# A change to a kernel

A Trainium2 kernel in Tile. Each change is traced through the code before it is run; then its result is given, and at the end why.

## The inputs

From the reference program:

~~~python
D_MODEL = 1024
BATCH = 1
SEQ = 256
DEPTH = 2
N_MEM = 256
N_A_LAYERS = DEPTH // 2
N_B_LAYERS = DEPTH - N_A_LAYERS
QBLOCK = 128
TOK_HEADS = 12
HEAD_DIM = 64
MEM_HEADS = 4
MEM_HEAD_DIM = 64
TOK_WIDTH = TOK_HEADS * HEAD_DIM
MEM_WIDTH = MEM_HEADS * MEM_HEAD_DIM
MIX_WIDTH = TOK_WIDTH + MEM_WIDTH
MLA_Q_RANK = 256
MLA_KV_RANK = 128
MLA_NOPE = 64
MLA_ROPE = 32
MLA_V = HEAD_DIM
ROPE_THETA = 10000.0
MLA_IN = MLA_Q_RANK + MLA_KV_RANK + MLA_ROPE + MEM_WIDTH
NSA_GROUPS = 2
NSA_HPG = TOK_HEADS // NSA_GROUPS
NSA_BRANCHES = 3
CMP_LEN = 32
CMP_STRIDE = 16
CMP_HIDDEN = 256
SEL_LEN = 64
SEL_TOPK = 16
WINDOW = 512
NSA_IN = TOK_WIDTH + TOK_HEADS * NSA_BRANCHES + MEM_WIDTH
NSA_KV = NSA_BRANCHES * 2 * NSA_GROUPS * HEAD_DIM
D_FF = 2816
DN_ALPHA = (2 * DEPTH) ** 0.25
DN_BETA = (8 * DEPTH) ** -0.25
LN_EPS = 1e-5
RMS_EPS = 1e-6
NEG = -1e30
FORCE_BONUS = 1e4
N_MIXERS = 2
N_A_LAYERS_2 = (DEPTH + N_MIXERS - 1) // N_MIXERS
N_B_LAYERS_2 = DEPTH // N_MIXERS
def setup_inputs(seed=0):
    out = dict(first_inputs(seed))
    for name, value in second_inputs(seed + 1).items():
        if name != "x":
            out[name + "_2"] = value
    return out
def setup_inputs(seed=0):
    import zlib
    import numpy as np
    out = dict(_drawn_inputs(seed))
    spreads = {}
    factors = {'mla_q_norm_g': 8.0,
     'mla_kv_norm_g': 8.0,
     'cmp_pos': 3.388,
     'cmp_b1': 8.0,
     'norm_g_2': 3.07,
     'hg_norm_g_2': 8.0,
     'lru_b_a_2': 50.492,
     'lru_b_x_2': 36.223,
     'final_g_2': 8.694,
     'lru_conv_b_2': 3.328}
    for name, (base, spread) in spreads.items():
        noise = np.random.default_rng([zlib.crc32(name.encode()), seed]).standard_normal(out[name].shape)
        drawn = base * np.exp(spread * noise) if base else spread * noise
        out[name] = __import__('jax').numpy.asarray(drawn.astype(out[name].dtype))
    for name, factor in factors.items():
        out[name] = (out[name] * factor).astype(out[name].dtype)
    return out
~~~

## The kernel

This version passes the check below. Parts that the changes do not touch are left out, as marked.

~~~python
import math
from collections import deque
from contextlib import ExitStack, contextmanager
import numpy as np
import concourse.bass as bass
import concourse.tile as tile
from concourse import mybir
F32 = mybir.dt.float32
F32R = mybir.dt.float32r
U32 = mybir.dt.uint32
AF = mybir.ActivationFunctionType
ALU = mybir.AluOpType
AX = mybir.AxisListType
PSUM = bass.MemoryType.PSUM
D = 1024
T = 256
KT = 8
NF = 22
ALPHA = float(4 ** 0.25)
BIG = 1e30
NEXP = 128
TOPK = 16
LEVELS = (1, 2, 4, 8, 16, 32, 64)
VEC_PARTS = (("ln_g", 48), ("ln_b", 48), ("mla_q_norm_g", 2), ("mla_kv_norm_g", 1), ("cmp_b1", 4),
# ... lines 25 to 27 left out
VEC_AT = {}
# ... lines 29 to 32 left out
VEC_N = _n
CST_PARTS = (("ident", 128), ("iota", 128), ("dist", 256), ("causal", 256), ("cos", 256), ("sin", 256),
             ("cbias", 360), ("cmask", 30), ("lev", 128 * 7))
CST_AT = {}
# ... lines 37 to 40 left out
CST_N = _n
def alibi_slopes(n):
    def pow2(k):
        start = 2.0 ** (-8.0 / k)
        return [start ** (i + 1) for i in range(k)]
    if math.log2(n).is_integer():
        s = pow2(n)
    else:
        c = 2 ** math.floor(math.log2(n))
        s = pow2(c) + pow2(2 * c)[0::2][: n - c]
    return [float(np.float32(x)) for x in s]
SLOPES = alibi_slopes(12)
def shape_constants():
    p = np.arange(128)
    c = np.zeros((128, CST_N), np.float32)
    def put(name, a):
        at, n = CST_AT[name]
        c[:, at:at + n] = np.asarray(a, np.float64).reshape(128, n).astype(np.float32)
    put("ident", np.eye(128))
    put("iota", np.tile(np.arange(128), (128, 1)))
# ... lines 61 to 88 left out
def col_tiles(w):
    k, n = w.shape
    return w.reshape(k // 128, 128, n // 128, 128).transpose(2, 1, 0, 3)
# ... lines 92 to 156 left out
class Kernel:
    def __init__(self, ctx, tc, A, out):
        self.tc, self.nc, self.A, self.out = tc, tc.nc, A, out
        nc = self.nc
        self.cp = ctx.enter_context(tc.tile_pool(name="cst", bufs=1))
        self.rawp = ctx.enter_context(tc.tile_pool(name="raw", bufs=3))
        self.hip = ctx.enter_context(tc.tile_pool(name="hi", bufs=3))
        self.pp = ctx.enter_context(tc.tile_pool(name="ps", bufs=4, space=PSUM))
# ... lines 165 to 170 left out
        self.X = self.cp.tile([128, KT, T], F32, name="X")
        self.XH = self.cp.tile([128, KT, T], F32R, name="XH")
        self.XL = self.cp.tile([128, KT, T], F32R, name="XL")
        nc.sync.dma_start(self.X, A["xT"])
        self.VEC = self.cp.tile([128, VEC_N], F32, name="VEC")
        nc.sync.dma_start(self.VEC, A["vec"])
        self.MOD = self.cp.tile([128, 2, 48], F32, name="MOD")
# ... lines 178 to 182 left out
    def const_tile(self, name, shape, v, pool=None):
        t = (pool or self.cp).tile(shape, F32, name=name)
        self.nc.vector.memset(t, v)
        return t
    def load_const(self, name, pool=None):
        at, n = CST_AT[name]
        t = (pool or self.cp).tile([128, n], F32, name="c_" + name)
        self.nc.sync.dma_start(t, self.A["cst"][:, at:at + n])
        return t
    def vec(self, name, i, n=1):
        at = VEC_AT[name] + i
        return self.VEC[:, at:at + n]
    def ps(self, tag="mm"):
        return self.pp.tile([128, 512], F32, name="ps_" + tag, tag=tag, bufs=4)
    def lo_engine(self):
        e = self.lo_pat[self.lo_n % len(self.lo_pat)]
        self.lo_n += 1
        return self.nc.vector if e == "V" else self.nc.gpsimd
    def split(self, src, hi, lo, eng=None):
        e = self.hi_pat[self.hi_n % len(self.hi_pat)]
        self.hi_n += 1
        if e == "V":
            self.nc.vector.tensor_copy(hi, src)
        else:
            self.nc.scalar.activation(hi, src, AF.Copy)
        (eng or self.lo_engine()).tensor_tensor(lo, src, hi, op=ALU.subtract)
    @staticmethod
    def shaped(t, shape):
        t = t[:, :int(np.prod(shape))]
        names = "abcd"[:len(shape)]
        if len(shape) == 1:
            return t
        return t.rearrange(f"p ({' '.join(names)}) -> p {' '.join(names)}", **dict(zip(names[1:], shape[1:])))
    def slot(self, kind):
        s = self.seq[kind]
        p = s[self.seq_n[kind] % len(s)]
        self.seq_n[kind] += 1
        return p
    @contextmanager
    def stream(self, raw, hi):
        with self.tc.tile_pool(name="xraw", bufs=raw) as r, self.tc.tile_pool(name="xhi", bufs=hi) as h:
            self.seq = {"raw": [self.rawp] * 3 + [r] * raw, "hi": [self.hip] * 3 + [h] * hi}
            self.seq_n = {"raw": 0, "hi": 0}
            yield
        self.seq = {"raw": [self.rawp], "hi": [self.hip]}
    def wload(self, src, shape, pool=None):
        r = self.shaped((pool or self.slot("raw")).tile([128, 1024], F32, name="raw", tag="raw"), shape)
        self.nc.sync.dma_start(r, src)
        return r
    def wsplit(self, src, shape):
        raw = self.wload(src, shape)
        p = self.slot("hi")
        hi = self.shaped(p.tile([128, 1024], F32R, name="hi", tag="hi"), shape)
        lo = self.shaped(p.tile([128, 1024], F32R, name="lo", tag="lo"), shape)
        self.split(raw, hi, lo)
        return hi, lo
    def mm3(self, out, w, x, first, last):
        mm = self.nc.tensor.matmul
        mm(out, w[0], x[0], start=first, stop=False)
        mm(out, w[0], x[1], start=False, stop=False)
        mm(out, w[1], x[0], start=False, stop=last)
    def linear(self, out, wsrc, kt, xin, chunk=8):
        k0 = 0
        while k0 < kt:
            n = min(chunk, kt - k0)
            hi, lo = self.wsplit(wsrc[:, k0:k0 + n, :], (n, 128))
            for k in range(n):
                kk = k0 + k
                self.mm3(out, (hi[:, k], lo[:, k]), (xin[0][:, kk], xin[1][:, kk]), kk == 0, kk == kt - 1)
            k0 += n
    @property
    def xin(self):
        return (self.XH, self.XL)
    def fill(self, n=1):
        for _ in range(n):
            if self.fills:
                self.fills.popleft()()
    def drain_fills(self):
        while self.fills:
            self.fills.popleft()()
    def split_x(self):
        for k in range(KT):
            self.split(self.X[:, k], self.XH[:, k], self.XL[:, k])
    def rstd(self, pool, var, eps):
        nc = self.nc
        sd = pool.tile([128, T], F32, name="sd", tag="sd", bufs=1)
        nc.scalar.activation(sd, var, AF.Sqrt, bias=eps)
        r = pool.tile([128, T], F32, name="rs", tag="rs", bufs=1)
        nc.vector.reciprocal(r, sd)
        return r
    def resid_sum(self, pool, k, ps):
        nc = self.nc
        X = self.X
        nc.vector.scalar_tensor_tensor(X[:, k], X[:, k], ALPHA, ps, op0=ALU.mult, op1=ALU.add)
        if k == 0:
            self.S = pool.tile([128, T], F32, name="S", tag="S", bufs=1)
        elif k == 1:
            nc.vector.tensor_add(self.S, X[:, 0], X[:, 1])
        else:
            nc.vector.tensor_add(self.S, self.S, X[:, k])
    def layer_norm(self, pool, l, n, split=True):
        nc, X = self.nc, self.X
        mu = self.ps("ax")[:, :T]
        nc.tensor.matmul(mu, self.ONED, self.S, start=True, stop=True)
        var = self.ps("ax")[:, :T]
        for q in range(4):
            xs = X[:, 2 * q:2 * q + 2]
            nc.vector.tensor_sub(xs, xs, mu[:, None, :].to_broadcast([128, 2, T]))
            sq = pool.tile([128, 2, T], F32, name="sq", tag="sq", bufs=2)
# ... lines 292 to 303 left out
    def ffn(self, l, i, split=True):
        nc, tc = self.nc, self.tc
        li = 2 * l + i
        with tc.tile_pool(name="ffn", bufs=2) as pool, self.stream(5, 4):
            AH = pool.tile([128, NF, T], F32R, name="AH", bufs=1)
            AL = pool.tile([128, NF, T], F32R, name="AL", bufs=1)
            for j in range(NF):
# ... lines 311 to 313 left out
                sg = pool.tile([128, T], F32, name="sg")
                nc.scalar.activation(sg, p[:, :T], AF.Silu)
                act = pool.tile([128, T], F32, name="act")
# ... lines 317 to 325 left out
    def softmax(self, pool, sc, bias, scale, n, gate=None):
        nc = self.nc
        z = pool.tile([128, T], F32, name="z", tag="z", bufs=3)
        st = pool.tile([128, 4], F32, name="st", tag="st", bufs=4)
        nc.vector.tensor_tensor_reduce(z[:, :n], sc, bias, -scale, 3e38, op0=ALU.add, op1=ALU.min,
                                       accum_out=st[:, 0:1])
        P = pool.tile([128, T], F32, name="P", tag="P", bufs=3)
        nc.scalar.activation(P[:, :n], z[:, :n], AF.Exp, scale=-1.0, bias=st[:, 0:1], accum_out=st[:, 1:2])
        nc.vector.tensor_scalar(st[:, 1:2], st[:, 1:2], 1e-30, None, op0=ALU.max)
        nc.vector.reciprocal(st[:, 2:3], st[:, 1:2])
        if gate is None:
# ... lines 337 to 340 left out
    def causal_pt(self, pool, score, bias, scale, gates):
        nc = self.nc
        pt = self.ps("ax")
        for a in range(2):
# ... lines 345 to 347 left out
            P = self.softmax(pool, sc[:, :n], bias[:, T - n:], scale, n, gates[a])
            for b in range(a + 1):
                dst = pt[:, 256:384] if b == 1 else pt[:, a * 128:(a + 1) * 128]
                nc.tensor.transpose(dst, P[:, b * 128:(b + 1) * 128], self.ident)
        PT = pool.tile([128, 384], F32, name="PT", tag="PT", bufs=4)
        nc.scalar.activation(PT, pt[:, :384], AF.Copy)
        return PT
    def mem_kv(self, pool, l):
        nc = self.nc
        km = pool.tile([128, 2, T], F32, name=f"km{l}", bufs=1)
        vm = pool.tile([128, 2, T], F32, name=f"vm{l}", bufs=1)
        def kpart(j):
            p = self.ps("ax")
            self.linear(p[:, :T], self.A["memk"][l, j], KT, self.mem)
            nc.scalar.activation(km[:, j], p[:, :T], AF.Copy)
# ... lines 363 to 380 left out
    def mem_attention(self, pool, l, qm, mixout):
        nc = self.nc
        km, vm = self.memkv[l]
        for h in range(4):
# ... lines 385 to 389 left out
            for a in range(2):
                sc = self.ps("mm")
                nc.tensor.matmul(sc[:, :T], qm[bs, i, a * 128:a * 128 + 128], km[bs, i], start=True, stop=True)
                P = self.softmax(pool, sc[:, :T], self.zero[:, :T], 0.125, T)
# ... lines 394 to 396 left out
            PT = pool.tile([128, 512], F32, name="PM", tag="PM", bufs=2)
# ... lines 398 to 403 left out
    def split_ps(self, p, hi, lo):
        self.nc.scalar.activation(hi, p, AF.Copy)
        self.nc.vector.tensor_tensor(lo, p, hi, op=ALU.subtract)
    def out_proj(self, pool, l, mix):
        for k in range(KT):
            p = self.ps()
            self.linear(p[:, :T], self.A["wout"][l, k], KT, mix)
            self.resid_sum(pool, k, p[:, :T])
        self.layer_norm(pool, l, 1)
    def rms_lat(self, pool, src, gains, n, ones, name):
        nc = self.nc
        ms = self.ps("ax")[:, :T]
        for i in range(n):
            sq = pool.tile([128, T], F32, name="sql", tag="sql", bufs=2)
# ... lines 418 to 420 left out
        nh = pool.tile([128, n, T], F32R, name=name + "h", bufs=1)
        nl = pool.tile([128, n, T], F32R, name=name + "l", bufs=1)
# ... lines 423 to 426 left out
    def rotate(self, pool, ps, out):
        nc = self.nc
        t = pool.tile([128, T], F32, name="rt", tag="rt", bufs=2)
        nc.vector.tensor_tensor(t, ps[:, T:], self.sin, op=ALU.mult)
        nc.vector.tensor_tensor(out, ps[:, :T], self.cos, op=ALU.mult)
        nc.gpsimd.tensor_tensor(out, out, t, op=ALU.add)
    def mla(self, l):
        nc, tc, A = self.nc, self.tc, self.A
        with tc.tile_pool(name="mla", bufs=1) as pool, self.stream(2, 2):
# ... lines 436 to 440 left out
            ckv = pool.tile([128, 1, T], F32, name="ckv")
            cq = pool.tile([128, 2, T], F32, name="cq")
            qm = pool.tile([128, 2, T], F32, name="qm")
            kr = pool.tile([128, T], F32, name="kr")
# ... lines 445 to 462 left out
            kn = pool.tile([128, 6, T], F32, name="kn")
            v = pool.tile([128, 2, 768], F32, name="v")
# ... lines 465 to 484 left out
            qn = pool.tile([128, 6, T], F32, name="qn")
            qr = pool.tile([128, 3, T], F32, name="qr")
# ... lines 487 to 499 left out
            mixh = pool.tile([128, KT, T], F32R, name="mixh")
            mixl = pool.tile([128, KT, T], F32R, name="mixl")
            for h in range(12):
                i, b, r = h // 2, 64 * (h % 2), 32 * (h % 4)
                bs, rs = slice(b, b + 64), slice(r, r + 32)
                def score(out, a, n):
                    ts = slice(a * 128, a * 128 + 128)
                    nc.tensor.matmul(out, qn[bs, i, ts], kn[bs, i, :n], start=True, stop=False)
                    nc.tensor.matmul(out, qr[rs, h // 4, ts], kr[rs, :n], start=False, stop=True)
                PT = self.causal_pt(pool, score, causal, 96 ** -0.5, (None, None))
# ... lines 510 to 518 left out
    def nsa_kv(self, pool):
        nc, A = self.nc, self.A
        kk = pool.tile([128, 2, T], F32, name="kk", bufs=1)
        vv = pool.tile([128, 2, T], F32, name="vv", bufs=1)
        kc = pool.tile([128, 16], F32, name="kc", bufs=1)
        vc = pool.tile([128, 2, 64], F32, name="vc", bufs=1)
        csm = pool.tile([128, 288], F32, name="csm", bufs=1)
        nc.sync.dma_start(csm, A["csm"])
        tp = pool
        for j in range(2):
            zz = tp.tile([128, 2, T + 16], F32, name="zz", tag="zz", bufs=1)
# ... lines 530 to 534 left out
            blk = tp.tile([128, 16, 2, 15], F32, name="blk", tag="blk", bufs=1)
# ... lines 536 to 542 left out
            bh = tp.tile([128, 16, 30], F32R, name="bh", tag="bh", bufs=1)
            bl = tp.tile([128, 16, 30], F32R, name="bl", tag="bl", bufs=1)
            b2 = blk.rearrange("p a g n -> p a (g n)")
            self.split(b2, bh, bl)
            hid = tp.tile([128, 2, 30], F32, name="hid", tag="hid", bufs=2)
# ... lines 548 to 586 left out
    def nsa(self, l):
        nc, tc, A = self.nc, self.tc, self.A
        kk, vv, kc, vc = self.nsakv
        with tc.tile_pool(name="nsa", bufs=1) as pool, self.stream(2, 2):
# ... lines 591 to 593 left out
            wg = pool.tile([128, KT, 36], F32, name="wg")
            nc.sync.dma_start(wg, A["nsag"])
            gate = pool.tile([128, 2, 36], F32, name="gate")
# ... lines 597 to 602 left out
            q = pool.tile([128, 8, T], F32, name="q")
# ... lines 604 to 608 left out
            PcT = pool.tile([128, 3, T], F32, name="PcT")
            for a in range(2):
                zc = pool.tile([128, 12, 15], F32, name="zc", tag="zc", bufs=2)
# ... lines 612 to 621 left out
                mx = pool.tile([128, 12, 2], F32, name="mx", tag="mx", bufs=2)
                nc.vector.tensor_reduce(mx[:, :, 0], zc, axis=AX.X, op=ALU.max)
                nc.vector.tensor_tensor(zc, zc, mx[:, :, 0:1].to_broadcast([128, 12, 15]), op=ALU.subtract)
                nc.scalar.activation(zc, zc, AF.Exp, scale=0.125)
                cm = cmask[:, 15 * a:15 * a + 15]
                nc.vector.tensor_tensor(zc, zc, cm[:, None, :].to_broadcast([128, 12, 15]), op=ALU.mult)
                nc.vector.tensor_reduce(mx[:, :, 0], zc, axis=AX.X, op=ALU.add)
                nc.vector.tensor_scalar(mx[:, :, 0], mx[:, :, 0], 1e-30, None, op0=ALU.max)
                nc.vector.reciprocal(mx[:, :, 1], mx[:, :, 0])
                g0 = gate[:, a].rearrange("p (h b) -> p h b", b=3)[:, :, 0]
                nc.vector.tensor_tensor(mx[:, :, 1], mx[:, :, 1], g0, op=ALU.mult)
                Pc = pool.tile([128, 12, 32], F32, name="Pc", tag="Pc", bufs=2)
# ... lines 634 to 641 left out
            mixh = pool.tile([128, KT, T], F32R, name="mixh")
            mixl = pool.tile([128, KT, T], F32R, name="mixl")
            for i in range(6):
                o = self.ps("mm")
                for g in range(2):
                    h = 6 * g + i
                    gs = slice(64 * g, 64 * g + 64)
                    bias = pool.tile([128, T], F32, name="ab", tag="ab", bufs=2)
# ... lines 650 to 652 left out
                    for b in range(2):
                        def score(out, a, n):
                            nc.tensor.matmul(out, q[gs, i, a * 128:a * 128 + 128], kk[gs, b, :n],
                                             start=True, stop=True)
                        gs_ = [gate[:, a, 3 * h + 1 + b:3 * h + 2 + b] for a in range(2)]
                        PT = self.causal_pt(pool, score, bias, 0.125, gs_)
# ... lines 659 to 664 left out
    def plan_ada(self, pool):
        nc = self.nc
        cb = pool.tile([128, D], F32, name="cb", bufs=1)
# ... lines 668 to 670 left out
        def one(l, j):
            w = self.wload(self.A["ada"][l, j], (D,), self.adap)
            nc.vector.scalar_tensor_tensor(w, w, 1.0, cb, op0=ALU.mult, op1=ALU.mult,
                                           accum_out=self.MOD[:, l, j:j + 1])
        for l in range(2):
            for j in range(48):
                self.fills.append(lambda l=l, j=j: one(l, j))
    def finish_ada(self):
        nc = self.nc
        nc.vector.tensor_tensor(self.MOD, self.MOD, self.vec("b_ada_2", 0, 96).rearrange("p (l j) -> p l j", j=48),
                                op=ALU.add)
        self.AC = self.cp.tile([128, 2, 2, KT], F32, name="AC")
        for l in range(2):
            for i in range(2):
                nc.vector.scalar_tensor_tensor(self.AC[:, l, i], self.MOD[:, l, 24 * i + 8:24 * i + 16], 1.0,
                                               self.vec("norm_g_2", (2 * l + i) * 8, 8), op0=ALU.add, op1=ALU.mult)
    def rms_mod(self, pool, l, i):
        nc, X = self.nc, self.X
        r = self.rms_all(pool)
        for k in range(KT):
            t = pool.tile([128, T], F32, name="hm", tag="hm", bufs=2)
            nc.vector.scalar_tensor_tensor(t, X[:, k], self.AC[:, l, i, k:k + 1], r, op0=ALU.mult, op1=ALU.mult)
            sh = self.MOD[:, l, 24 * i + k:24 * i + k + 1]
            nc.scalar.activation(self.XH[:, k], t, AF.Identity, bias=sh)
            nc.vector.tensor_scalar(t, t, sh, None, op0=ALU.add)
            self.lo_engine().tensor_tensor(self.XL[:, k], t, self.XH[:, k], op=ALU.subtract)
    def rms_all(self, pool):
        nc, X = self.nc, self.X
        ms = self.ps("ax")[:, :T]
        for k in range(KT):
            sq = pool.tile([128, T], F32, name="sqx", tag="sqx", bufs=2)
            nc.scalar.activation(sq, X[:, k], AF.Square)
            nc.tensor.matmul(ms, self.ONED, sq, start=k == 0, stop=k == KT - 1)
        return self.rstd(pool, ms, self.eps6)
    def gated_resid(self, l, i, k, ps):
        g = self.MOD[:, l, 24 * i + 16 + k:24 * i + 17 + k]
        self.nc.vector.scalar_tensor_tensor(self.X[:, k], ps, g, self.X[:, k], op0=ALU.mult, op1=ALU.add)
    def hgrn(self, l):
        nc, tc, A = self.nc, self.tc, self.A
        with tc.tile_pool(name="hg", bufs=1) as pool, self.stream(2, 1):
# ... lines 711 to 714 left out
            v = pool.tile([128, 2, D], F32, name="v")
# ... lines 716 to 723 left out
                            m = nc.tensor.matmul
                            m(p[a], self.XH[:, q, ts], hi[:, k], start=q == 0, stop=False)
                            m(p[a], self.XH[:, q, ts], lo[:, k], start=False, stop=False)
                            m(p[a], self.XL[:, q, ts], hi[:, k], start=False, stop=q == 7)
                for a in range(2):
                    nc.scalar.activation(v[:, a, n * 512:n * 512 + 512], p[a], AF.Copy)
            O = pool.tile([128, KT, T], F32, name="O")
            for pr in range(4):
                Q = pool.tile([128, 2, 2, T], F32, name="Q", tag="Q", bufs=2)
                K = pool.tile([128, 2, 2, T], F32, name="K", tag="K", bufs=2)
                q = pool.tile([128, 2, T], F32, name="q", tag="q", bufs=2)
                f = pool.tile([128, 2, 2, T], F32, name="f", tag="f", bufs=2)
                p = self.ps()
                for s in range(2):
                    self.linear(p[:, s * T:(s + 1) * T], A["hgin"][6 * pr + s], KT, self.xin)
                nc.scalar.activation(q.rearrange("p a b -> p (a b)"), p, AF.Copy)
                for d in range(2):
                    p = self.ps()
                    for s in range(2):
                        self.linear(p[:, s * T:(s + 1) * T], A["hgin"][6 * pr + 2 + 2 * d + s], KT, self.xin)
                    nc.scalar.activation(f[:, d].rearrange("p a b -> p (a b)"), p, AF.Sigmoid)
                    for s in range(2):
                        h = 2 * pr + s
                        nc.vector.tensor_scalar(f[:, d, s], f[:, d, s], lb[:, 5, h:h + 1], lb[:, 4, h:h + 1],
                                                op0=ALU.mult, op1=ALU.add)
                    nc.vector.tensor_scalar(K[:, d], f[:, d], -1.0, 1.0, op0=ALU.mult, op1=ALU.add)
                for d in range(2):
                    nc.vector.tensor_tensor(Q[:, 1 - d], q, f[:, d], op=ALU.mult)
                AT = pool.tile([128, 2, 2, T], F32, name="AT", tag="AT", bufs=2)
                ks = pool.tile([128, 2, T], F32, name="ks", tag="ks", bufs=1)
                nc.gpsimd.tensor_tensor(ks, K[:, 0], K[:, 1], op=ALU.add)
                pd = self.ps("ax")
                for s in range(2):
                    for a in range(2):
                        ts = slice(a * 128, a * 128 + 128)
                        nc.tensor.matmul(pd[:, (2 * s + a) * 128:(2 * s + a + 1) * 128], ks[:, s, ts], q[:, s, ts],
                                         start=True, stop=True)
                for s in range(2):
                    for a in range(2):
                        nc.scalar.activation(AT[:, s, a, a * 128:a * 128 + 128],
                                             pd[:, (2 * s + a) * 128:(2 * s + a + 1) * 128], AF.Copy)
                E = f
                for li, h in enumerate(LEVELS):
                    nb = T // (2 * h)
                    pl = self.ps("ax")
                    def mixed(X, s, a):
                        ap0 = X[:, 0, s, a * 128:a * 128 + 128]
                        n = 64 // h
                        base = ap0.ap
                        return bass.AP(tensor=ap0.tensor, offset=ap0.offset,
                                       ap=[list(base[0]), [2 * h, n], [2 * T + h, 2], [1, h]])
                    def half(x, par):
                        return x.rearrange("p s (b two h) -> p (s b) two h", two=2, h=h)[:, :, par]
                    KC = pool.tile([128, 2, T], F32, name="KC", tag="KC", bufs=2)
                    for par in range(2):
                        nc.scalar.activation(half(KC, par), half(K[:, par], par), AF.Copy)
                    for s in range(2):
                        for a in range(2):
                            nc.tensor.matmul(pl[:, (2 * s + a) * 128:(2 * s + a + 1) * 128],
                                             KC[:, s, a * 128:a * 128 + 128], mixed(Q, s, a), start=True, stop=True)
                    mk = lev[:, li].bitcast(U32)
                    for s in range(2):
                        for a in range(2):
                            nc.vector.copy_predicated(AT[:, s, a, a * 128:a * 128 + 128], mk,
                                                      pl[:, (2 * s + a) * 128:(2 * s + a + 1) * 128])
                    nQ = pool.tile([128, 2, 2, T], F32, name="Q", tag="Q", bufs=2)
                    e = [E[:, d] for d in range(2)] if h == 1 else E
                    eb = [x.rearrange("p s (b two) -> p (s b) two", two=2) for x in e]
                    for dst, src, par, oth, eng in (
                            (nQ[:, 1], Q[:, 1], 1, eb[0][:, :, 0:1], nc.vector),
                            (nQ[:, 0], Q[:, 0], 0, eb[1][:, :, 1:2], nc.vector),
                            (K[:, 0], K[:, 0], 0, eb[0][:, :, 1:2], nc.vector),
                            (K[:, 1], K[:, 1], 1, eb[1][:, :, 0:1], nc.gpsimd)):
                        eng.tensor_tensor(half(dst, par), half(src, par), oth.to_broadcast([128, 2 * nb, h]), op=ALU.mult)
                    for d in range(2):
                        nc.vector.tensor_copy(half(nQ[:, d], 1 - d), half(Q[:, d], 1 - d))
                    nE = []
                    for d in range(2):
                        t = pool.tile([128, T], F32, name=f"E{d}", tag=f"E{d}", bufs=2)
                        tt = t[:, :2 * nb].rearrange("p (s b) -> p s b", s=2)
                        nc.vector.tensor_tensor(tt,
                                                e[d].rearrange("p s (b two) -> p s b two", two=2)[:, :, :, 0],
                                                e[d].rearrange("p s (b two) -> p s b two", two=2)[:, :, :, 1],
                                                op=ALU.mult)
                        nE.append(tt)
                    E = nE
                    Q = nQ
                px = self.ps("ax")
                for s in range(2):
                    nc.tensor.matmul(px[:, 2 * s * 128:(2 * s + 1) * 128], K[:, 0, s, 0:128], Q[:, 1, s, 128:256],
                                     start=True, stop=True)
                    nc.tensor.matmul(px[:, (2 * s + 1) * 128:(2 * s + 2) * 128], K[:, 1, s, 128:256],
                                     Q[:, 0, s, 0:128], start=True, stop=True)
                for s in range(2):
                    nc.scalar.activation(AT[:, s, 0, 128:256], px[:, 2 * s * 128:(2 * s + 1) * 128], AF.Copy)
                    nc.scalar.activation(AT[:, s, 1, 0:128], px[:, (2 * s + 1) * 128:(2 * s + 2) * 128], AF.Copy)
                po = self.ps("ax")
                for s in range(2):
                    h = 2 * pr + s
                    for a in range(2):
                        nc.tensor.matmul(po[:, s * T:(s + 1) * T], v[:, a, h * 128:h * 128 + 128], AT[:, s, a],
                                         start=a == 0, stop=a == 1)
                nc.scalar.activation(O[:, 2 * pr:2 * pr + 2].rearrange("p a b -> p (a b)"), po, AF.Copy)
            G = pool.tile([128, KT, T], F32, name="G")
            for i in range(4):
                p = self.ps()
                for s in range(2):
                    self.linear(p[:, s * T:(s + 1) * T], A["hgin"][24 + 2 * i + s], KT, self.xin)
                nc.scalar.activation(G[:, 2 * i:2 * i + 2].rearrange("p a b -> p (a b)"), p, AF.Silu)
            yh = pool.tile([128, KT, T], F32R, name="yh")
            yl = pool.tile([128, KT, T], F32R, name="yl")
            for h in range(KT):
                sq = pool.tile([128, T], F32, name="sqo", tag="sqo", bufs=2)
                nc.scalar.activation(sq, O[:, h], AF.Square)
                ms = self.ps("ax")[:, :T]
                nc.tensor.matmul(ms, o128, sq, start=True, stop=True)
                r = self.rstd(pool, ms, self.eps6)
                nc.vector.scalar_tensor_tensor(O[:, h], O[:, h], self.vec("hg_norm_g_2", h), r,
                                               op0=ALU.mult, op1=ALU.mult)
                nc.gpsimd.tensor_tensor(O[:, h], O[:, h], G[:, h], op=ALU.mult)
                self.split(O[:, h], yh[:, h], yl[:, h])
            for k in range(KT):
                p = self.ps()
                self.linear(p[:, :T], A["hgout"][k], KT, (yh, yl))
                self.gated_resid(l, 0, k, p[:, :T])
    def prepare(self):
        nc = self.nc
        lb = self.lb = self.cp.tile([128, 6, 8], F32, name="lb")
        raw = self.vec("hg_lb_2", 0, 8)
        nc.vector.tensor_sub(lb[:, 0], raw, raw)
        nc.scalar.activation(lb[:, 1], lb[:, 0], AF.Exp)
        nc.vector.reciprocal(lb[:, 2], lb[:, 1])
        nc.vector.tensor_tensor(lb[:, 3], lb[:, 1], lb[:, 2], op=ALU.mult)
        nc.vector.tensor_sub(lb[:, 4], lb[:, 3], lb[:, 3])
        nc.vector.tensor_scalar(lb[:, 5], lb[:, 4], -1.0, 1.0, op0=ALU.mult, op1=ALU.add)
        lam = self.vec("lru_lam_2", 0, 16)
        w = self.sp = self.cp.tile([128, 6, 16], F32, name="spw")
        nc.scalar.activation(w[:, 0], lam, AF.Abs)
        nc.scalar.activation(w[:, 0], w[:, 0], AF.Exp, scale=-1.0)
        nc.vector.tensor_scalar(w[:, 1], w[:, 0], 2.0, None, op0=ALU.add)
        nc.vector.reciprocal(w[:, 2], w[:, 1])
        nc.vector.tensor_tensor(w[:, 1], w[:, 0], w[:, 2], op=ALU.mult)
        nc.vector.tensor_tensor(w[:, 2], w[:, 1], w[:, 1], op=ALU.mult)
        nc.vector.memset(w[:, 3], 1.0 / 17)
        for n in (15, 13, 11, 9, 7, 5, 3, 1):
            nc.vector.tensor_tensor(w[:, 3], w[:, 3], w[:, 2], op=ALU.mult)
            nc.vector.tensor_scalar(w[:, 3], w[:, 3], 1.0 / n, None, op0=ALU.add)
        nc.vector.scalar_tensor_tensor(w[:, 3], w[:, 3], 2.0, w[:, 1], op0=ALU.mult, op1=ALU.mult)
        nc.vector.tensor_scalar(w[:, 4], lam, -1.0, 0.0, op0=ALU.mult, op1=ALU.max)
        nc.vector.tensor_tensor(w[:, 3], w[:, 3], w[:, 4], op=ALU.add)
        nc.vector.tensor_scalar(w[:, 4], w[:, 3], 4.0, None, op0=ALU.mult)
        nc.vector.tensor_scalar(w[:, 5], w[:, 3], -8.0, None, op0=ALU.mult)
    def accumulate(self, acc, hi, lo, xh, xl, first, last):
        m = self.nc.tensor.matmul
        for k in range(KT):
            o = acc[k // 2][:, (k % 2) * T:(k % 2 + 1) * T]
            m(o, hi[:, k], xh, start=first and k % 2 == 0, stop=False, skip_group_check=True)
            m(o, hi[:, k], xl, start=False, stop=False, skip_group_check=True)
            m(o, lo[:, k], xh, start=False, stop=last and k % 2 == 1, skip_group_check=True)
    def lru(self, l):
        nc, tc, A = self.nc, self.tc, self.A
        with tc.tile_pool(name="lru", bufs=1) as pool, self.stream(3, 3):
            w = self.sp
            self.rms_mod(pool, l, 0)
            xc = pool.tile([128, KT, T], F32, name="xc")
            xch = pool.tile([128, KT, T], F32R, name="xch")
            xcl = pool.tile([128, KT, T], F32R, name="xcl")
            cw = lambda j, k: self.vec("lru_conv_w_2", 8 * j + k)
            for i in range(4):
                p = self.ps()
                for s in range(2):
                    self.linear(p[:, s * T:(s + 1) * T], A["lruin"][2 * i + s], KT, self.xin)
                for s in range(2):
                    k = 2 * i + s
                    ps = p[:, s * T:(s + 1) * T]
                    nc.scalar.activation(xc[:, k], ps, AF.Identity, scale=cw(2, k), bias=self.vec("lru_conv_b_2", k))
                    for j, o in ((0, -2), (1, -1), (3, 1)):
                        d0, d1 = max(0, -o), T - max(0, o)
                        nc.vector.scalar_tensor_tensor(xc[:, k, d0:d1], ps[:, d0 + o:d1 + o], cw(j, k),
                                                       xc[:, k, d0:d1], op0=ALU.mult, op1=ALU.add)
                    self.split(xc[:, k], xch[:, k], xcl[:, k])
            R = pool.tile([128, 2, KT, T], F32, name="R")
            IG = pool.tile([128, 2, KT, T], F32, name="IG")
            HS = pool.tile([128, 2, KT, T], F32, name="HS")
            self.hi_pat = "V"
            S = []
            for b in range(4):
                for d in range(2):
                    hi, lo = self.wsplit(A["lrug"][b, d], (2, 2, 2, 128))
                    for gt in range(2):
                        p = self.ps("ax")
                        for n in range(2):
                            for k in range(2):
                                self.mm3(p[:, n * T:(n + 1) * T], (hi[:, gt, n, k], lo[:, gt, n, k]),
                                         (xch[:, 2 * b + k], xcl[:, 2 * b + k]), k == 0, k == 1)
                        dst = (R, IG)[gt]
                        bias = ("lru_b_a_2", "lru_b_x_2")[gt]
                        for n in range(2):
                            k = 2 * b + n
                            c = 8 * d + k
                            nc.scalar.activation(dst[:, d, k], p[:, n * T:(n + 1) * T], AF.Sigmoid,
                                                 bias=self.vec(bias, c))
                            S.append(dst[:, d, k])
                            if gt == 0:
                                nc.scalar.activation(HS[:, d, k], R[:, d, k], AF.Tanh, scale=w[:, 4, c:c + 1])
                    k2 = slice(2 * b, 2 * b + 2)
                    nc.gpsimd.tensor_tensor(IG[:, d, k2], IG[:, d, k2], xc[:, k2], op=ALU.mult)
            Y = pool.tile([128, KT, T], F32, name="Y")
            yh = pool.tile([128, KT, T], F32R, name="yh")
            yl = pool.tile([128, KT, T], F32R, name="yl")
            late = pool.tile([128, 3], F32, name="late")
            def zero_after(i, x):
                nc.vector.tensor_scalar(late[:, i:i + 1], x, 0.0, 0.0, op0=ALU.max, op1=ALU.min)
            zero_after(0, S[-1][:, 0:1])
            for k in range(KT):
                for d in range(2):
                    c = 8 * d + k
                    nc.scalar.activation(R[:, d, k], R[:, d, k], AF.Exp, scale=w[:, 5, c:c + 1], bias=late[:, 0:1])
            zero_after(1, R[:, 1, KT - 1, 0:1])
            for i in range(4):
                ks = slice(2 * i, 2 * i + 2)
                for d in range(2):
                    nc.scalar.activation(HS[:, d, ks], HS[:, d, ks], AF.Sqrt, bias=late[:, 1:2])
                    if i == 3 and d == 1:
                        zero_after(2, HS[:, 1, KT - 1, 0:1])
                    nc.vector.scalar_tensor_tensor(HS[:, d, ks], R[:, d, ks], 1.0, HS[:, d, ks],
                                                   op0=ALU.add, op1=ALU.mult)
                    (nc.vector, nc.gpsimd)[d].tensor_tensor(IG[:, d, ks], IG[:, d, ks], HS[:, d, ks], op=ALU.mult)
                    rv = (lambda x: x[:, ::-1]) if d else (lambda x: x)
                    for k in range(2 * i, 2 * i + 2):
                        nc.vector.tensor_tensor_scan(rv(HS[:, d, k]), rv(R[:, d, k]), rv(IG[:, d, k]), 0.0,
                                                     op0=ALU.mult, op1=ALU.add)
                nc.vector.tensor_tensor(HS[:, 0, ks], HS[:, 0, ks], HS[:, 1, ks], op=ALU.add)
            self.lo_pat = "P"
            for i in range(4):
                p = self.ps()
                for s in range(2):
                    self.linear(p[:, s * T:(s + 1) * T], A["lruin"][8 + 2 * i + s], KT, self.xin)
                nc.scalar.activation(Y[:, 2 * i:2 * i + 2].rearrange("p a b -> p (a b)"), p, AF.Gelu_apprx_tanh,
                                     bias=late[:, 2:3])
            self.hi_pat = "A"
            self.lo_pat = "VP"
            acc = [self.ps("ax") for _ in range(4)]
            for k in range(KT):
                nc.gpsimd.tensor_tensor(HS[:, 0, k], HS[:, 0, k], Y[:, k], op=ALU.mult)
                self.split(HS[:, 0, k], yh[:, k], yl[:, k])
                hi, lo = self.wsplit(A["lruout"][k], (8, 128))
                self.accumulate(acc, hi, lo, yh[:, k], yl[:, k], k == 0, k == KT - 1)
            for k in range(KT):
                self.gated_resid(l, 0, k, acc[k // 2][:, (k % 2) * T:(k % 2 + 1) * T])
    def peer(self, l):
        nc, tc, A = self.nc, self.tc, self.A
        with ExitStack() as st:
            with tc.tile_pool(name="pmod", bufs=1) as mp:
                self.rms_mod(mp, l, 1)
            pool = st.enter_context(tc.tile_pool(name="peer", bufs=1))
            M = pool.tile([128, NEXP, T], F32, name="M")
            tail = M[:, 104:128].rearrange("p a b -> p (a b)")
            SV = [tail[:, a * 256:a * 256 + 256].rearrange("p (h j) -> p h j", j=16) for a in range(2)]
            SI = [tail[:, 512 + a * 256:768 + a * 256].rearrange("p (h j) -> p h j", j=16) for a in range(2)]
            scratch = tail[:, 1024:]
            CA = [scratch[:, i * 512:i * 512 + 256] for i in range(2)]
            CB = [scratch[:, i * 512 + 256:i * 512 + 512] for i in range(2)]
            EQ = scratch[:, 1024:3072]
            IDX = scratch[:, 3072:3840].rearrange("p (i t) -> p i t", t=T)
            HB = scratch[:, 3840:4096].rearrange("p (s h j) -> p s h j", h=8, j=16)
            QB = [scratch[:, 4096 + i * 256:4352 + i * 256] for i in range(2)]
            SB = [scratch[:, 4608 + i * 128:4736 + i * 128] for i in range(2)]
            kt = [self.wload(A["keys"][l, :, 8 * i:8 * i + 8], (8, 128)) for i in range(2)]
            def first_level(hp, sc, a):
                v = SV[a][:, hp]
                ix = SI[a][:, hp].bitcast(U32)
                s2 = SB[a]
                nc.vector.max(v[:, 0:8], sc)
                nc.vector.max_index(ix[:, 0:8], v[:, 0:8], sc)
                nc.vector.match_replace(s2, v[:, 0:8], sc, -3e38)
                nc.vector.max(v[:, 8:16], s2)
                nc.vector.max_index(ix[:, 8:16], v[:, 8:16], s2)
            sc = [None, None]
            self.lo_pat = "P"
            for hp in range(16):
                p = self.ps()
                self.linear(p[:, :T], A["wq"][l, hp], KT, self.xin)
                q = QB[hp % 2]
                nc.scalar.activation(q, p[:, :T], AF.Copy)
                for a in range(2):
                    if hp % 4 == 0:
                        sc[a] = self.ps("ax")
                    s = sc[a][:, (hp % 4) * 128:(hp % 4) * 128 + 128]
                    nc.tensor.matmul(s, q[:, a * 128:a * 128 + 128], kt[hp // 8][:, hp % 8], start=True, stop=True)
                if hp % 4 == 3:
                    for i in range(4):
                        for a in range(2):
                            first_level(hp - 3 + i, sc[a][:, i * 128:i * 128 + 128], a)
            todo = deque()
            TOP = [IDX[:, 0, a * 128:a * 128 + 128].rearrange("p (h j) -> p h j", j=16) for a in range(2)]
            POS = [IDX[:, 1, a * 128:a * 128 + 128].rearrange("p (h j) -> p h j", j=16) for a in range(2)]
            def second_level(h, a):
                ca, cb = CA[h % 2], CB[h % 2]
                s1, s2 = SV[a][:, 2 * h], SV[a][:, 2 * h + 1]
                nc.vector.tensor_tensor(ca.rearrange("p (a b) -> p a b", b=16),
                                        s1[:, :, None].to_broadcast([128, 16, 16]),
                                        s2[:, None, :].to_broadcast([128, 16, 16]), op=ALU.add)
                t, ix = TOP[a][:, h], POS[a][:, h].bitcast(U32)
                nc.vector.max(t[:, 0:8], ca)
                nc.vector.max_index(ix[:, 0:8], t[:, 0:8], ca)
                nc.vector.match_replace(cb, t[:, 0:8], ca, -3e38)
                nc.vector.max(t[:, 8:16], cb)
                nc.vector.max_index(ix[:, 8:16], t[:, 8:16], cb)
            def decode(a):
                w = IDX[:, 2, a * 128:a * 128 + 128].rearrange("p (h j) -> p h j", j=16)
                st_ = pool.tile([128, 2, 8], F32, name="gst", tag="gst", bufs=1)
                nc.vector.tensor_tensor(w, TOP[a], TOP[a][:, :, 0:1].to_broadcast([128, 8, 16]), op=ALU.subtract)
                nc.scalar.activation(w, w, AF.Exp)
                nc.vector.tensor_reduce(st_[:, 0], w, axis=AX.X, op=ALU.add)
                nc.vector.reciprocal(st_[:, 1], st_[:, 0])
                nc.vector.tensor_tensor(w, w, st_[:, 1][:, :, None].to_broadcast([128, 8, 16]), op=ALU.mult)
                pos = POS[a].bitcast(U32)
                hb = HB
                nc.vector.tensor_scalar(hb[:, 0].bitcast(U32), pos, 4, None, op0=ALU.logical_shift_right)
                nc.vector.tensor_scalar(hb[:, 1].bitcast(U32), pos, 15, None, op0=ALU.bitwise_and)
                nc.vector.tensor_copy(hb, hb.bitcast(U32))
                nc.vector.tensor_copy(SI[a], SI[a].bitcast(U32))
                e = EQ.rearrange("p (h k j) -> p h k j", k=16, j=16)
                io = self.iota[:, 0:16]
                for s in range(2):
                    src = SI[a].rearrange("p (h s) j -> p h s j", s=2)[:, :, s]
                    dst = (TOP[a], POS[a])[s]
                    for h in range(8):
                        nc.vector.tensor_tensor(e[:, h], hb[:, s, h][:, :, None].to_broadcast([128, 16, 16]),
                                                io[:, None, :].to_broadcast([128, 16, 16]), op=ALU.is_equal)
                        nc.vector.tensor_tensor(e[:, h], e[:, h], src[:, h][:, None, :].to_broadcast([128, 16, 16]),
                                                op=ALU.mult)
                    nc.vector.tensor_reduce(dst, e, axis=AX.X, op=ALU.add)
            CT = pool.tile([128, 3, T], F32, name="CT")
            def turn(a):
                p = self.ps("ax")
                for i in range(3):
                    nc.tensor.transpose(p[:, i * 128:i * 128 + 128], IDX[:, i, a * 128:a * 128 + 128], self.ident)
                nc.scalar.activation(CT[:, :, a * 128:a * 128 + 128],
                                     p[:, :384].rearrange("p (a b) -> p a b", b=128), AF.Copy)
            for a in range(2):
                for h in range(8):
                    todo.append((2.2, lambda h=h, a=a: second_level(h, a)))
                todo.append((14, lambda a=a: decode(a)))
                todo.append((0.5, lambda a=a: turn(a)))
            done = [0, 0]
            def gates(g):
                t0 = 4 * g
                ts = slice(t0, t0 + 4)
                oh = pool.tile([128, 2, 4, 128], F32, name="oh", tag="oh", bufs=2)
                io = self.iota[:, None, :].to_broadcast([128, 4, 128])
                nc.vector.tensor_tensor(oh[:, 1], io, CT[:, 1, ts][:, :, None].to_broadcast([128, 4, 128]),
                                        op=ALU.is_equal)
                for t in range(4):
                    nc.vector.tensor_scalar(oh[:, 0, t], self.iota, CT[:, 0, t0 + t:t0 + t + 1],
                                            CT[:, 2, t0 + t:t0 + t + 1], op0=ALU.is_equal, op1=ALU.mult)
                p = self.ps()
                for t in range(4):
                    nc.tensor.matmul(p[:, t * 128:t * 128 + 128], oh[:, 1, t], oh[:, 0, t], start=True, stop=True)
                pv = p.rearrange("p (t i) -> p i t", i=128)
                n = done[0]
                if n:
                    nc.vector.tensor_tensor(M[:, :n, ts], M[:, :n, ts], pv[:, :n], op=ALU.mult)
                if n < NEXP:
                    nc.scalar.activation(M[:, n:, ts], pv[:, n:], AF.Copy)
                done[1] = t0 + 4
            def u_tile(i):
                p = self.ps()
                self.linear(p[:, :T], A["pu"][l, i], KT, self.xin)
                n = done[1]
                if n < T:
                    nc.scalar.activation(M[:, i, n:], p[:, n:T], AF.Gelu_apprx_tanh)
                if n:
                    ga = pool.tile([128, T], F32, name="ga", tag="al", bufs=2)
                    nc.scalar.activation(ga[:, :n], p[:, :n], AF.Gelu_apprx_tanh)
                    nc.vector.tensor_tensor(M[:, i, :n], M[:, i, :n], ga[:, :n], op=ALU.mult)
                done[0] = i + 1
            acc = [None]
            def v_tile(i):
                if acc[0] is None:
                    acc[0] = [self.ps("ax") for _ in range(4)]
                hi, lo = self.wsplit(A["pv"][l, i], (8, 128))
                ah = pool.tile([128, T], F32R, name="ah", tag="ah", bufs=2)
                al = pool.tile([128, T], F32R, name="al", tag="al", bufs=2)
                self.split(M[:, i], ah, al, nc.vector)
                self.accumulate(acc[0], hi, lo, ah, al, i == 0, i == NEXP - 1)
            budget = 0.0
            ng = T // 4
            g = 0
            self.lo_pat = "PPPPPPPV"
            for i in range(NEXP):
                u_tile(i)
                if todo:
                    budget += 2.4
                    while todo and budget >= todo[0][0]:
                        c, fn = todo.popleft()
                        budget -= c
                        fn()
# ... lines 1123 to 1140 left out
    def final(self):
        nc, X = self.nc, self.X
        with self.tc.tile_pool(name="fin", bufs=1) as pool:
            r = self.rms_all(pool)
            for k in range(KT):
                nc.vector.scalar_tensor_tensor(X[:, k], X[:, k], self.vec("final_g_2", k), r,
                                               op0=ALU.mult, op1=ALU.mult)
                nc.sync.dma_start(self.out[:, k], X[:, k])
    def store_x(self):
        self.nc.sync.dma_start(self.out, self.X)
    def run(self, phases):
# ... lines 1152 to 1156 left out
        with ExitStack() as st:
            bp = st.enter_context(tc.tile_pool(name="blk", bufs=1))
            self.adap = st.enter_context(tc.tile_pool(name="ada", bufs=2))
# ... lines 1160 to 1164 left out
            for l in range(2):
                if f"ffn{l}0" in phases:
                    if l == 1:
                        self.nsa_kv(st.enter_context(tc.tile_pool(name="nsakv", bufs=1)))
                    self.ffn(l, 0)
                if ("mla", "nsa")[l] in phases:
                    with tc.tile_pool(name="memp", bufs=1) as mp:
                        memf = mp.tile([128, KT, T], F32, name="memf")
                        nc.sync.dma_start(memf, self.A["memT"])
                        mh = mp.tile([128, KT, T], F32R, name="memh")
                        ml = mp.tile([128, KT, T], F32R, name="meml")
# ... lines 1176 to 1194 left out
ALL = ("ada", "ffn00", "mla", "ffn01", "ffn10", "nsa", "ffn11", "hgrn", "peer0", "lru", "peer1", "final")
def body(tc, args, out, phases=ALL):
    with ExitStack() as ctx:
        Kernel(ctx, tc, args, out).run(phases)
def kernel(**inputs):
# ... lines 1200 to 1204 left out
    for name, a in arrays.items():
        feed[f"in_{name}_dram"] = a
        args[name] = nc.dram_tensor(f"in_{name}_dram", a.shape, mybir.dt.from_np(a.dtype), kind="ExternalInput").ap()
    out = nc.dram_tensor("out_0_dram", (128, KT, T), F32, kind="ExternalOutput").ap()
# ... lines 1209 to 1214 left out
~~~

## The check

Each version is built for the chip and then run in the instruction-level simulator with its race detector on. The run must end, and the outputs must be finite and agree with the reference within bounds. A version can fail by a data race, a semaphore race, a deadlock, NaN or inf, wrong values, a read of memory that it has not written, or a refusal by the build. The simulator fills memory that was never written with NaN and refuses most reads of bytes that still belong to an earlier tile. Tile gives a tile its slot at its first write; tiles of one tag take their slots in the order in which the code first writes them, while other ready work may be reordered; a deadlock over slots is found when the kernel is built.

## Change 1, to the kernel above

~~~diff
--- before.py
+++ after.py
@@ -933,7 +933,7 @@
             yl = pool.tile([128, KT, T], F32R, name="yl")
             late = pool.tile([128, 3], F32, name="late")
             def zero_after(i, x):
-                nc.vector.tensor_scalar(late[:, i:i + 1], x, 0.0, 0.0, op0=ALU.max, op1=ALU.min)
+                nc.scalar.activation(late[:, i:i + 1], x, AF.Relu, scale=-1.0)
             zero_after(0, S[-1][:, 0:1])
             for k in range(KT):
                 for d in range(2):
~~~

### Trace

1. The diff has one hunk, inside `zero_after` in `lru`. The VectorE `tensor_scalar` with `op0=ALU.max, op1=ALU.min` against 0.0 and 0.0 becomes `nc.scalar.activation(late[:, i:i + 1], x, AF.Relu, scale=-1.0)`. It touches `late` [128, 3] F32 in SBUF, one column per call, and reads one column of IG, R or HS. Three calls use it: i = 0, 1, 2. No pool tag, PSUM bank or shape changes.

2. What value does each column receive? The old form gave min(max(x, 0), 0) = 0 for every finite x. The new form gives relu(-x), by the Trainium skill's ScalarE page, where ACTIVATE computes func(scale * in + bias). It is zero only where x >= 0, so the sign of each x decides.

3. Call 0: `zero_after(0, S[-1][:, 0:1])`. S is appended with `dst[:, d, k]`; the last trip is b=3, d=1, gt=1, n=1, so k=7 and the entry is IG[:, 1, 7]. It was written by `AF.Sigmoid`, in (0, 1). Afterwards `nc.gpsimd.tensor_tensor(IG[:, d, k2], IG[:, d, k2], xc[:, k2], op=ALU.mult)` with k2 = slice(6, 8) runs in the same (b=3, d=1) trip, outside the `gt` loop.

4. Is S[-1] still the sigmoid when call 0 reads it? The multiply is written in the b/d loop, before `Y = pool.tile` and before `zero_after(0, ...)`. S[-1] is an access pattern over the same bytes, not a copy. Tile tracks the RAW dependency from the gpsimd write to the read, so the read sees sigmoid * xc[:, 7, 0]. The multiply is in place, and xc[:, 7, 0] is a convolution output: scale times projection plus `lru_conv_b_2` plus neighbours, with no rectifier. It has either sign over 128 channels.

5. Column 0 is therefore max(0, -sigmoid*xc[p, 7, 0]), positive on roughly half the partitions, unless all 128 values happened to be non-negative. Nothing printed makes them so; `lru_conv_b_2` is scaled by 3.328, with its base draw not printed, but a bias drawn of one sign is not indicated by any line.

6. Where does column 0 go? `nc.scalar.activation(R[:, d, k], R[:, d, k], AF.Exp, scale=w[:, 5, c:c + 1], bias=late[:, 0:1])` for k = 0..7 and d = 0, 1: all sixteen tiles. On an affected partition with column value e, R becomes exp(-8*sp*r + e), that is the decay multiplied by exp(e). This hits every k at that partition, so about half of all channels in both directions.

7. What size is e? The sigmoid gate is at most 1 and xc is a projection of the modulated normalised stream plus a scaled bias. Its exact scale rests on inputs not printed, but an e of 0.1 already changes a decay near 0.9 to about 0.995, and a scan over 256 steps amplifies it. A decay above 1 is possible: then the scan `op0=ALU.mult, op1=ALU.add` grows by a^256; at a = 1.2 that is near 2e20, and at a = 1.5 about 1e45, past fp32. Overflow would need decays near 1.41 or above, since 1.41^256 is about 1e38.

8. Call 1: x = R[:, 1, 7, 0], an Exp result, positive, so relu(-x) is 0. Column 1 is sound. Call 2: x = HS[:, 1, 7, 0], a Sqrt result of Tanh(R * w[:, 4]) with R a sigmoid and w[:, 4] = 4 times a softplus, non-negative; relu(-x) gives 0. Columns 1 and 2 close.

9. Legality: Relu is in every table set, per the ScalarE table page's filler functions. The output is SBUF F32 and the input is SBUF F32. `late` columns are disjoint, each written before its bias reader in program order, and Tile orders the cross-engine and same-engine accesses. ScalarE issuing the write adds only forward dependencies: call 0 waits on the gpsimd multiply, which waits on earlier activations, so no cycle forms.

10. Could the `HS` expression produce NaN? HS = sqrt(tanh) is independent of column 0; then `(R + 1) * HS` is finite, so the input to the scan is finite. Only scan growth could reach inf. Decays near 1 come from small softplus or small gates; with `lru_b_a_2` scaled by 50.492 many gates may sit near 0 or 1, so near-1 decays with positive e are plausible, and e above 0.35 would then suffice for inf.

11. Weighing: the certain fault is a nonzero exponent bias on partitions where xc[p, 7, 0] is negative, because the gpsimd multiply overwrote the sigmoid in place. The decays are wrong on every schedule. Whether they end as finite wrong values or overflow depends on magnitudes; growth needs the gate near zero together with a sizeable e over nearly all 256 steps. Finite wrong values is the likelier forecast, with overflow a substantial second.

Verdict before the run: it gives wrong values (chance of passing: 4 in 100).

### Result

The version produced NaN or inf.

~~~text
NonfiniteError: HS_26396 has 8057 nonfinite elements, 12.29400634765625%
~~~

## Trying a fix

Steps 3 to 6 found the fault; step 10 foresaw overflow. 8057 nonfinite elements are 12.294 percent of 65536, the size of one `HS[:, d, ks]` view. `AF.Relu` with `scale=-1.0` passes negative gated IG into `late[:, 0:1]`. The repair tried here is to give zero for either sign.

~~~diff
--- before.py
+++ after.py
@@ -934,5 +934,5 @@
             late = pool.tile([128, 3], F32, name="late")
             def zero_after(i, x):
-                nc.scalar.activation(late[:, i:i + 1], x, AF.Relu, scale=-1.0)
+                nc.scalar.activation(late[:, i:i + 1], x, AF.Relu, scale=0.0)
             zero_after(0, S[-1][:, 0:1])
             for k in range(KT):
~~~

With `scale=0.0` each finite `x` becomes zero before Relu, so all three columns of `late` are zero and the Exp bias vanishes, as in the first kernel. The helper stays on ScalarE and still reads `x`, so its dependencies remain. No tile, slot or bank changes. The remaining risks are special treatment of a zero scale and a nonfinite `x`, which would give NaN; the three inputs are finite once the bias is zero. Chance of passing: 94 in 100.

The patched version passed the check.

The run confirms that `scale=0.0` cures the fault: Relu receives zero for either sign, and the helper stays on ScalarE, still reading `x` and so keeping its dependencies. It gives up the old clamp's zero for an infinite `x`, where 0·inf makes the value that enters Relu NaN; what Relu returns for NaN is not settled here. The run does not settle which instruction wrote the reported values; the patched version was not run on a chip.

## Why change 1 failed

`S.append(dst[:, d, k])` stores a view, so a later read through it returns what the bytes hold then, here the product left by the in-place gpsimd multiply. Relu with a negative scale is zero only for non-negative input. The original clamp, max then min with 0, gave 0 for any finite input.

The rule comes from the code plus the Trainium skill's ScalarE formula `func(scale * in + bias)`; a chip would compute the same wrong bias.

The trace in hindsight. Steps 3 to 6 reached the real cause; the wrong step is 11, "Finite wrong values is the likelier forecast". It demanded "the gate near zero together with a sizeable e over nearly all 256 steps", though step 10 had just found that a small softplus also gives decays near 1, and that an e above 0.35 is then enough.

The bias is constant along the scan, so it applies at every step by construction. A single partition with a strongly negative xc[p, 7, 0] and a small softplus or gate would suffice to fail the check, out of 128 partitions, eight k and two directions. The printed `'lru_b_a_2': 50.492` and `'lru_b_x_2': 36.223` multiply the gate biases, which allows gates saturated on some channels, though the base draws are not printed: r near 0 (decay near 1) and a sigmoid near 1 (e near -xc). The trace weighed a typical channel when the check fails on the worst one. The exact size of xc is not fixed by the printed lines.

Step 10's "finite, so the input to the scan is finite" assumes that R itself does not overflow, which was not shown; the run of the patched version does not settle it either.

To carry over. When a data-dependent zero loses a two-sided clamp, check the sign of the bytes at the moment they are read, after any in-place rewrite of the saved view. If the value feeds a scan's decay exponent, judge overflow by the worst channel over all steps.
